# A change to a kernel

A Trainium2 kernel in raw Bass. Each change is traced through the code before it is run; then its result is given, and at the end why.

## The inputs

From the reference program:

~~~python
D_MODEL = 1024
BATCH = 1
SEQ = 256
DEPTH = 2
GRID_W = 64
CTX_LEN = 256
ATT_HEADS = 8
ATT_KV_HEADS = 2
ATT_HEAD_DIM = 64
ATT_GROUP = ATT_HEADS // ATT_KV_HEADS
WINDOW = 128
ATT_BLOCK = 128
ATT_SPAN = ATT_BLOCK + 2 * WINDOW
ROPE_THETA = 10000.0
ML_HEADS = 4
ML_QK_DIM = 64
ML_V_DIM = 128
ML_CHUNK = 64
ML_CONV = 5
GATE_CAP = 15.0
ATT_WIDTH = ATT_HEADS * ATT_HEAD_DIM
ATT_KV_WIDTH = ATT_KV_HEADS * ATT_HEAD_DIM
ML_QK_WIDTH = ML_HEADS * ML_QK_DIM
ML_WIDTH = ML_HEADS * ML_V_DIM
ML_GATES = 4 * ML_HEADS
MIX_WIDTH = ATT_WIDTH + ML_WIDTH
SPLIT_SIZES = (ATT_WIDTH, ATT_KV_WIDTH, ATT_KV_WIDTH, ML_QK_WIDTH, ML_QK_WIDTH, ML_WIDTH, ML_WIDTH, ML_GATES)
IN_WIDTH = ATT_WIDTH + 2 * ATT_KV_WIDTH + 2 * ML_QK_WIDTH + 2 * ML_WIDTH + ML_GATES
FFN_DIM = 2816
N_EXPERTS = 8
TOP_K = 2
EPS = 1e-6
HEAD_DIM = 64
N_MIX_HEADS = D_MODEL // HEAD_DIM
CONV_WIDTH = D_MODEL // 4
CONV_GROUPS = CONV_WIDTH // HEAD_DIM
RET_HEADS = (N_MIX_HEADS - CONV_GROUPS) // 2
def setup_inputs(seed=0):
    out = dict(first_inputs(seed))
    for name, value in second_inputs(seed + 1).items():
        if name != "x":
            out[name + "_2"] = value
    return out
def setup_inputs(seed=0):
    import zlib
    import numpy as np
    out = dict(_drawn_inputs(seed))
    spreads = {}
    factors = {'norm1_g': 3.488,
     'norm2_g': 3.143,
     'conv_b': 7.092,
     'attn_sink': 8.0,
     'g_att': 5.706,
     'g_ml': 7.583,
     'b_router': 8.0,
     'rel_bias_2': 5.198}
    for name, (base, spread) in spreads.items():
        noise = np.random.default_rng([zlib.crc32(name.encode()), seed]).standard_normal(out[name].shape)
        drawn = base * np.exp(spread * noise) if base else spread * noise
        out[name] = jnp.asarray(drawn.astype(out[name].dtype))
    for name, factor in factors.items():
        out[name] = (out[name] * factor).astype(out[name].dtype)
    return out
~~~

## The kernel

This version passes the check below. Parts that the changes do not touch are left out, as marked.

~~~python
import math
import numpy as np
import concourse.bass as bass
from concourse import mybir
from contextlib import ExitStack
F32 = mybir.dt.float32
F32R = mybir.dt.float32r
BF16 = mybir.dt.bfloat16
ALU = mybir.AluOpType
ACT = mybir.ActivationFunctionType
AX = mybir.AxisListType
RING = 4
# ... lines 13 to 19 left out
EPS = 1e-6
# ... lines 21 to 30 left out
    at, out = 0, {}
# ... lines 32 to 41 left out
    at, out = 0, {}
# ... lines 43 to 88 left out
    den = np.zeros((128, 4, 4))
# ... lines 90 to 128 left out
    def up(self, *keys, free=()):
        self.n += 1
        for k in keys:
            self.value[k] = self.n
        for t in free:
            self.value["free", t] = self.n
        return self.sem, 1
# ... lines 136 to 138 left out
    def at(self, *key):
        if self.known:
            return self.sem, self.value[key]
        return self.sem, 0
    def now(self):
        return self.sem, self.n
# ... lines 145 to 147 left out
    def wait_ge(self, sem, value):
        if self.seen.get(id(sem), 0) < value:
            self.seen[id(sem)] = value
            self.e.wait_ge(sem, value)
# ... lines 152 to 165 left out
def schedule():
# ... lines 167 to 188 left out
    for l in range(2):
# ... lines 190 to 223 left out
        for part in range(2):
# ... lines 225 to 263 left out
        else:
            out.append(("route",))
            for e_ in range(8):
                part = [("chosen", e_)]
# ... lines 268 to 360 left out
    for st in steps:
# ... lines 362 to 367 left out
        self.at, self.plan, self.held, self.n = {}, [], [], 0
        self.unit, self.units, self.stage_of, self.first, self.last = {}, [], [], {}, []
        used = SLOT
        stage, stretch = None, 0
        for st in single(steps):
# ... lines 373 to 402 left out
def build(nc, np_cols, nc_cols):
    ctx = ExitStack()
    steps = schedule()
    W = Stream(steps)
    with ctx:
        def sb(name, cols, dt=F32):
            return ctx.enter_context(nc.sbuf_tensor(name, [128, cols], dt))
        def sem(name):
            return ctx.enter_context(nc.semaphore(name))
        sums = Signal(sem("sums_done"))
        vec = Signal(sem("vector_done"))
# ... lines 414 to 432 left out
        with nc.sbuf_tensor("YSl", [128, 2048], F32R) as YSlt:
# ... lines 434 to 436 left out
        with nc.sbuf_tensor("XTr", [128, 8 * 512], F32R) as XTr:
            pass
        XT = sb("XT", 8 * 512)
        with nc.sbuf_tensor("HTr", [128, 8 * 512], F32R) as HTr:
            pass
        HT = sb("HT", 8 * 512)
# ... lines 443 to 449 left out
        def share(*tensors):
            with ExitStack() as part:
                return [part.enter_context(nc.sbuf_tensor(n_, [128, w_], d_)) for n_, w_, d_ in tensors]
        CROW, JUNK, arena = share(("CROW", 2048, F32), ("JUNK", 2048, BF16), ("arena", 24432, F32))
# ... lines 454 to 472 left out
        def par(name, i=0, w=1, rows=128):
            o = players[name][0] + i
            return PR[0:rows, o:o + w]
        def con(name, i=0, w=None, rows=128):
            o, full = clay[name]
            w = full if w is None else w
            o += i
            if o >= n_cs:
                return CD[0:rows, o - n_cs:o - n_cs + w]
            return CS[0:rows, o:o + w]
        def view(t, off, *dims):
            n = 1
            for d in dims:
                n *= d
            a = t[:, off:off + n]
            if len(dims) == 1:
                return a
            names = "abcd"[:len(dims)]
            return a.rearrange(f"p ({' '.join(names)}) -> p {' '.join(names)}",
                               **{names[i]: dims[i] for i in range(len(dims))})
        X = view(XT, 0, 8, 512)
        H = view(HT, 0, 8, 512)
        xs = slice(256, 512)
# ... lines 496 to 498 left out
        mrow = view(arena, 1024, 1024)[0:2, :]
        bstage = view(arena, 0, 384)
# ... lines 501 to 505 left out
            return view(MS, 32 * l + (0 if name == "n1g" else 16), 8, 2)
        Q = view(arena, 0, 4, 512)
        KZ = view(arena, 2048, 4, 512)
        V_A = view(arena, 4096, 4, 128)
# ... lines 510 to 535 stand in the diff
        AS = view(AS0, 0, 2, 512)
        GSH, GSL = view(GSH0, 0, 2, 512), view(GSL0, 0, 2, 512)
        HH, HL = view(HH0, 0, 8, 512), view(HTr, 0, 8, 512)
        rb = view(BIAS, 768, 128)
        toe = bass.AP(scratch.tensor, 127, [[383, 128], [128 * 384, 6], [1, 256]])
# ... lines 541 to 548 left out
        YA = view(HT, 2048, 8, 256)
# ... lines 550 to 578 left out
        def wap(piece, c=0, w=None):
            n, off, full = W.at[piece]
# ... lines 581 to 596 left out
        items = [(h, d, s) for h in range(4) for d in range(2) for s in ((0, 1, 2, 3), (1, 0, 3, 2))[d]]
        def ranges(l, d, s):
            t0 = 256 * l
            if d == 0:
                full = [(128 * (s + 1), 512)]
            elif s < 2:
                full = [(0, 128 * s), (256, 512)]
            else:
                full = [(256, 128 * s)]
            full = [(max(a, t0), e) for a, e in full if e > max(a, t0)]
            dg = 128 * s if 128 * s >= t0 else None
            merged = []
            for a, e in sorted(full + ([(dg, dg + 128)] if dg is not None else [])):
                if merged and merged[-1][1] == a:
                    merged[-1] = (merged[-1][0], e)
                else:
                    merged.append((a, e))
            return full, dg, merged
        bank, holder, prior = {}, {}, {}
# ... lines 616 to 622 left out
                if ("free", prior[tile]) in signal.value:
                    w.wait_ge(*signal.at("free", prior[tile]))
            return banks[bank[tile]]
        def take(w, tile):
            assign(tile)
            return cleared(w, tile)
        def give(*tiles):
            for t in tiles:
                order.append(bank[t])
        def psum(tile):
            return banks[bank.get(tile, 0)]
# ... lines 634 to 648 left out
        def tensor_program(e):
            w = Lane(e)
            def mm(out, lhsT, rhs, start, stop):
                return e.matmul(out, lhsT, rhs, start=start, stop=stop, skip_group_check=True)
# ... lines 653 to 662 left out
            def everywhere(tile, col, cols, offset=0, held=False):
                b = take(w, ("wide", tile))
                for n_, c in enumerate(cols):
                    o = offset + 128 * n_
                    i = mm(b[:, o:o + 128], TOK[:, col + c:col + c + 1].to_broadcast([128, 128]), con("I"), True, True)
                i.then_inc(*sums.up(("wide", tile)))
                if not held:
                    give(("wide", tile))
# ... lines 671 to 690 left out
            def by_halves(st, tile, dst, hi, lo, ready):
                pieces = st[2]
                done = 0
                for n_, p in enumerate(pieces):
                    u, wh, wl = unit(p[0])
                    w.wait_ge(*lo_ready.at(u))
                    for j in range(len(p[3])):
# ... lines 698 to 700 left out
                        first, last_ = k == 0, n_ == len(pieces) - 1 and j == len(p[3]) - 1
# ... lines 702 to 706 left out
            def attend(l, i):
                tiles = tiles1(l)
# ... lines 709 to 757 left out
            def beside(l, name):
# ... lines 759 to 774 left out
                elif name == "uc_mm":
                    b = take(w, ("uc", l))
                    w.wait_ge(*vec.at("u", l))
                    w.wait_ge(*pool.at("zr", l))
# ... lines 779 to 784 left out
            def join_part(l, m, ks):
                t0 = 256 * l
                tile = ("wo", l, m)
                for k in ks:
                    p = (tile, k)
                    w.wait_ge(*loaded(p))
                    if k < 4:
                        w.wait_ge(*vec.at("att_norm", l, k))
                    else:
                        w.wait_ge(*vec.at("cat", l, k - 4))
                    i = mm(psum(tile)[:, 0:512 - t0], wap(p), AT[:, k, t0:512] if k < 4 else H[:, k, t0:512], k == 0, k == 7)
                if ks[-1] == 7:
                    i.then_inc(*sums.up(tile))
                    give(tile)
            def memory(l):
# ... lines 800 to 819 stand in the diff
                        if i % 4 == 0:
                            nb = take(w, ("nb", l, i // 4))
                            w.wait_ge(*vec.at("nm", l))
                            mm(nb[:, t0:512], con("eh", 128 * h, 128), MX[:, d, t0:512], True,
                               True).then_inc(*sums.up(("nb", l, i // 4)))
                        b = take(w, ("ms", l, i))
                        cover = ranges(l, d, s)[2]
                        lo, hi = cover[0][0], cover[-1][1]
                        mm(b[:, lo:hi], KMZ[:, h, 128 * s:128 * s + 128], QM[:, h // 2, lo:hi], True,
                           True).then_inc(*sums.up(("ms", l, i)))
                    if 1 <= i < len(items) + 1:
                        give(("ms", l, i - 1))
                        if i % 4 == 0:
                            give(("nb", l, i // 4 - 1))
                    if i >= 2:
# ... lines 835 to 854 stand in the diff
                            w.wait_ge(*act.at("root", stat))
# ... lines 856 to 882 stand in the diff
                sums.note(("bar", "route"))
                tile = ("logits",)
                b = take(w, tile)
                for tb in range(2):
                    for k in range(8):
                        w.wait_ge(*act.at("n2", 1, k))
                        m = mm(b[:, 8 * tb:8 * tb + 8], H[:, k, 256 + 128 * tb:384 + 128 * tb], wr[:, k, :], k == 0, k == 7)
                m.then_inc(*sums.up(tile))
                for tb in range(2):
                    for hf in range(2):
                        b = take(w, ("htok", tb, hf))
                        for k in range(4):
                            m = e.transpose(b[:, 128 * k:128 * k + 128],
                                            H[:, 4 * hf + k, 256 + 128 * tb:384 + 128 * tb], con("I"))
# ... lines 897 to 899 left out
                tri, ones = con("tri"), con("one")
# ... lines 901 to 906 left out
                mm(b[0:1, 16:24], ones[:, 0:1], sel[:, 1, :], False, True).then_inc(*sums.up(("places",)))
# ... lines 908 to 1091 left out
            for st in steps:
# ... lines 1093 to 1166 left out
                elif kind == "vm":
                    _, l, part, tb = st
# ... lines 1169 to 1300 left out
        def scalar_program(e):
# ... lines 1302 to 1306 left out
            def apply(out, in_, func, bias=0.0, scale=1.0):
                return e.activation(out, in_, func, bias=bias, scale=scale)
# ... lines 1309 to 1328 left out
            def modulated(what, l, shift, name, t0, parts=False):
                for k in range(8):
                    w.wait_ge(*vec.at(what + "m", l, k))
                    for c, (u, v) in ((0, (256, 512)), (1, (0, 256))):
                        if u >= t0:
                            apply(H[:, k, u:v], H[:, k, u:v], ACT.Identity, bias=MD(l)[:, 8 * shift + k, c:c + 1],
                                  scale=MSV(l, name)[:, k, c:c + 1]).then_inc(*act.up((what, l, k)))
# ... lines 1336 to 1338 left out
            def evict(tile, out, in_, key=None):
                w.wait_ge(*sums.at(*tile))
                copy(out, in_).then_inc(*act.up(key or tile, free=[tile]))
            def attend(l, i):
                tiles = tiles1(l)
# ... lines 1344 to 1354 left out
                if i < n_t:
# ... lines 1356 to 1361 left out
                    e.activation(PB1[:, i % 3, 0:n], psum(("sc", l, i))[:, 0:n], ACT.Exp, bias=col[:, 2:3], scale=0.125,
                                 accum_out=col[:, 4:5]).then_inc(*act.up(("exp", l, i), free=[("sc", l, i)]))
                    apply(col[:, 3:4], par(f"sink{l}", h), ACT.Exp, bias=col[:, 2:3]).then_inc(*act.up(("sink", l, i)))
            def beside(l, name):
                t0 = 256 * l
                lf = LF[0:4, :, :]
                if name == "convs":
                    for j in range(4):
                        s0 = 0 if (j >= 2 or t0 == 0) else 1
                        lo = 256 * s0
                        bias = par(f"cb{l}", j)
                        w.wait_ge(*vec.at("conv", l, j))
                        if j < 2:
                            apply(QM[:, j, lo:512], cv[:, j, lo:512], ACT.Silu, bias=bias).then_inc(*act.up(("convs", l)))
                        else:
                            w.wait_ge(*pool.at("clear", l, 1))
                            for r in (0, 64):
                                h = 2 * (j - 2) + r // 64
                                apply(KMZ[r:r + 64, h, :], cv[r:r + 64, j, :], ACT.Silu,
                                      bias=bias[r:r + 64, :]).then_inc(*act.up(("convs", l)))
                elif name in ("g1", "g3"):
                    gi = int(name[1])
                    w.wait_ge(*pool.at("zr", l))
                    evict(("g", l, gi), LF[0:4, gi // 2, :], psum(("g", l, gi))[0:4, :])
                elif name == "lf_exp":
                    w.wait_ge(*act.at("g", l, 3))
                    apply(lf, lf, ACT.Exp, scale=-1.0).then_inc(*act.up(("lf_exp", l)))
                elif name == "lf_ln":
                    w.wait_ge(*act.at("lf_exp", l))
                    apply(lf, lf, ACT.Ln, bias=1.0).then_inc(*act.up(("lf_ln", l)))
                elif name == "em":
                    w.wait_ge(*vec.at("bcmx", l))
                    apply(BC[0:4, :, :], BC[0:4, :, :], ACT.Exp, scale=-1.0).then_inc(*act.up(("em", l)))
# ... lines 1395 to 1408 stand in the diff
                    ucol = UC[:, 16 * d + 4 * s + h:16 * d + 4 * s + h + 1]
                    nb = psum(("nb", l, j // 4))
                    w.wait_ge(*sums.at("nb", l, j // 4))
                    w.wait_ge(*vec.at("uc", l))
                    if j >= 2:
                        w.wait_ge(*vec.at("sw", l, j - 2))
                    if dg is not None:
                        w.wait_ge(*vec.at("diag", l, j))
                    for a, z in full:
                        apply(WT[:, j % 2, a:z], nb[:, a:z], ACT.Exp,
                              bias=ucol).then_inc(*act.up(("wt", l, j), free=[("nb", l, j // 4)]))
                    if dg is not None:
                        apply(WT[:, j % 2, dg:dg + 128], WT[:, j % 2, dg:dg + 128],
                              ACT.Exp).then_inc(*act.up(("wt", l, j)))
                    if j == 1:
                        squares(stat, lambda k: AT[:, k, t0:512], SQ1, 512 - t0, 4, lambda k: vec.at("av", l, 1, 3),
# ... lines 1425 to 1440 stand in the diff
                return fn(0)
            def picked(e_):
                for i in range(4):
                    w.wait_ge(*sums.at("pick", e_, i))
                    copy(HGh[:, 2 * i:2 * i + 2, :], psum(("pick", e_, i))[:, :].rearrange("p (d n) -> p d n", d=2)
                         ).then_inc(*act.up(("hgh", e_, i)))
            def sized(part, wide):
                for st in part:
# ... lines 1449 to 1451 left out
                    elif kind == "gate":
# ... lines 1453 to 1457 left out
                        halves(wide, lambda h: apply(ASE[:, h, 0:cw_], psum(("ab", e_, j, h))[:, 0:cw_], ACT.Silu)).then_inc(
# ... lines 1459 to 1481 left out
            def attend2(l, i):
# ... lines 1483 to 1490 left out
                if i < 12:
# ... lines 1492 to 1497 left out
                    e.activation(PB2[:, i % 3, 0:nk], SS[:, i % 3, 0:nk], ACT.Exp, bias=col[:, 2:3], scale=1.0,
                                 accum_out=col[:, 4:5]).then_inc(*act.up(("exp2", l, i)))
# ... lines 1500 to 1505 left out
            def norm(l, n):
# ... lines 1507 to 1512 left out
                for k in range(8):
                    w.wait_ge(*vec.at("scaled", l, n, k))
                    apply(X[:, k, xs], X[:, k, xs], ACT.Identity,
                          bias=par(f"l{n + 1}b{l}", k)).then_inc(*act.up(("normed", l, n, k)))
# ... lines 1517 to 1527 left out
            for st in steps:
# ... lines 1529 to 1554 left out
                elif kind == "evict":
# ... lines 1556 to 1564 left out
                    elif what == "gate":
                        w.wait_ge(*vec.at("bg", l))
                        w.wait_ge(*sums.at(*tile))
                        apply(GR[0:16, :], b[0:16, :], ACT.Tanh, bias=bg,
                              scale=1.0 / 15.0).then_inc(*act.up(tile, free=[tile]))
                    elif what == "cp":
                        j = tile[2]
                        u = t0 if j < 2 else 0
                        w.wait_ge(*pool.at("clear", l, 2))
                        w.wait_ge(*sums.at(*tile))
                        for si in ((0, 1) if u == 0 else (1,)):
                            copy(CP[:, j, 260 * si + 2:260 * si + 258],
                                 b[:, 256 * si - u:256 * si - u + 256]).then_inc(*act.up(tile, free=[tile]))
                    elif what == "om":
                        evict(tile, OM[:, tile[2], t0:512], b[:, 0:nT])
                elif kind == "swap":
                    b = psum(("swap", l))
                    w.wait_ge(*sums.at("swap", l))
                    w.wait_ge(*pool.at("clear", l, 0))
                    copy(KZ[64:128, 1, :], b[64:128, :]).then_inc(*act.up(("kz", l, 1)))
                    copy(KZ[0:64, 2, :], b[0:64, :]).then_inc(*act.up(("kz", l, 2), free=[("swap", l)]))
                elif kind == "tok":
                    l = st[1][1]
                    for tb in range(4):
                        evict(("va", l, tb), V_A[:, tb, :], psum(("va", l, tb))[:, 0:128])
# ... lines 1590 to 1596 stand in the diff
                    beside(l, st[2])
                elif kind == "gate_out":
                    t0 = 256 * l
                    for m in range(4):
                        w.wait_ge(*act.at("om", l, m))
                        apply(OM[:, m, t0:512], OM[:, m, t0:512], ACT.Sigmoid).then_inc(*act.up(("sig", l, m)))
                elif kind == "memory":
                    memory(l)
                elif kind == "ffn":
                    w.wait_ge(*sums.at("wo", 0, 7))
                    split_high(W.first["ffn"], UNITS)
# ... lines 1608 to 1725 left out
        def vector_program(e):
# ... lines 1727 to 1730 left out
            def tt(out, a, b, op):
                return e.tensor_tensor(out, a, b, op)
            def ts(out, a, s1, s2, op0, op1=None):
                if s2 is None:
                    return e.tensor_scalar(out, a, s1, None, op0)
                return e.tensor_scalar(out, a, s1, s2, op0, op1)
            def stt(out, a, s, b, op0, op1):
                return e.scalar_tensor_tensor(out=out, in0=a, scalar=s, in1=b, op0=op0, op1=op1)
# ... lines 1739 to 1762 left out
            def pump(l, m):
# ... lines 1764 to 1766 left out
                for c in range(2):
                    if junk[c]:
                        w.wait_ge(vec.sem, junk[c])
                    e.tensor_tensor_reduce(out=JUNK[:, 1024 * c:1024 * c + 1024], in0=wap(piece), in1=crow[:, c, :],
                                           scale=1.0, scalar=0.0, op0=ALU.mult, op1=ALU.add,
                                           accum_out=MD(l)[:, m, c:c + 1]).then_inc(*vec.up(piece))
# ... lines 1773 to 1783 left out
            def evict(tile, out, in_, key=None):
                w.wait_ge(*sums.at(*tile))
                e.tensor_copy(out, in_).then_inc(*vec.up(key or tile, free=[tile]))
# ... lines 1787 to 1802 left out
            def attend(l, i):
                tiles = tiles1(l)
# ... lines 1805 to 1822 left out
            def beside(l, name):
# ... lines 1824 to 1859 left out
                elif name == "u":
                    w.wait_ge(*vec.at("bc2", l))
                    tt(LF[0:4, :, :], ROW[0:4, :, :], BC[0:4, :, :], ALU.subtract).then_inc(*vec.up(("u", l)))
                elif name == "mx0":
                    w.wait_ge(*vec.at("u", l))
                    scan(MX[0:4, 0, :], LF[0:4, 0, :], LF[0:4, 0, :], 0.0, ALU.max, ALU.max).then_inc(*vec.up(("mx0", l)))
# ... lines 1866 to 1868 left out
                elif name == "mx2":
                    w.wait_ge(*vec.at("mx1", l))
                    scan(MX[0:4, 1, 256:512][:, ::-1], LF[0:4, 1, 256:512][:, ::-1], LF[0:4, 1, 256:512][:, ::-1],
                         MX[0:4, 1, 0:1], ALU.max, ALU.max).then_inc(*vec.up(("mx2", l)))
                elif name == "bcmx":
                    w.wait_ge(*vec.at("mx2", l))
                    tt(BC[0:4, :, :], BC[0:4, :, :], MX[0:4, :, :], ALU.add).then_inc(*vec.up(("bcmx", l)))
                elif name == "nm":
                    w.wait_ge(*vec.at("bcmx", l))
                    ts(MX[0:4, :, :], MX[0:4, :, :], -1.0, None, ALU.mult).then_inc(*vec.up(("nm", l)))
                elif name == "emt":
                    evict(("emt", l), EMT[:, 2 * l:4, :], psum(("emt", l))[:, 16 * l:32].rearrange("p (t c) -> p t c", c=8))
                elif name == "uc":
                    evict(("uc", l), UC, psum(("uc", l))[:, 0:32])
            def memory(l):
                t0 = 256 * l
                nT = 512 - t0
# ... lines 1886 to 1949 stand in the diff
                    if j == 2:
                        inverse(stat, 4 - 2 * l, 1.0 / 512.0, EPS)
                    for k in {5: (0, 1), 6: (2, 3)}.get(j, ()):
                        w.wait_ge(*sums.at("wide", stat))
                        stt(AT[:, k, t0:512], AT[:, k, t0:512], par(f"gatt{l}", k), psum(("wide", stat))[:, 0:nT], ALU.mult,
# ... lines 1955 to 1968 stand in the diff
                for c, (u_, v_) in ((0, (256, 512)), (1, (0, 256))):
                    if u_ >= lo:
                        stt(X[:, m, u_:v_], psum(tile)[:, u_ - lo:v_ - lo], MD(l)[:, 8 * chunk + m, c:c + 1], X[:, m, u_:v_],
                            ALU.mult, ALU.add).then_inc(*vec.up(key, free=[tile]))
            def route():
                inverse(("stat", 1, "n2g"), 2, 1.0 / 1024.0, EPS)
# ... lines 1975 to 1978 left out
                split_low(W.first["route"], UNITS)
                bro = par("br", 0, 8).unsqueeze(1).to_broadcast([128, 2, 8])
                pref = con("pref").unsqueeze(1).to_broadcast([128, 2, 8])
                w.wait_ge(*sums.at("logits"))
                tt(LG, psum(("logits",))[:, 0:16].rearrange("p (t e) -> p t e", e=8), bro,
                   ALU.add).then_inc(*vec.up(("logits",), free=[("logits",)]))
                def top(src, oneh, val, key):
# ... lines 1986 to 1988 left out
                    tt(tm, src, val[:, :, 0:1].to_broadcast([128, 2, 8]), ALU.is_equal).then_inc(*vec.up(key))
# ... lines 1990 to 2160 left out
            for st in steps:
# ... lines 2162 to 2183 left out
                elif kind == "rope":
# ... lines 2185 to 2188 left out
                    tt(TMP1[:, m % 2, 0:256], psum(tile)[:, 0:256], con("sin1"), ALU.mult).then_inc(
                        *vec.up(("turn1", l, m), free=[tile]))
                    tt(q, q, con("cos1"), ALU.mult).then_inc(*vec.up(("turn2", l, m)))
                    w.wait_ge(*vec.now())
                    tt(q, q, TMP1[:, m % 2, 0:256], ALU.add).then_inc(*vec.up(tile))
                elif kind == "swap":
                    w.wait_ge(*vec.at("rope", l, 4))
                    w.wait_ge(*pool.at("clear", l, 0))
                    e.tensor_copy(KZ[0:64, 0, :], KF[0:64, :]).then_inc(*vec.up(("kz", l, 0)))
                    e.tensor_copy(KZ[64:128, 3, :], KF[64:128, :]).then_inc(*vec.up(("kz", l, 3)))
                elif kind == "evict" and st[1][0] == "gate":
                    l = st[1][1]
                    ts(bg, par(f"bg{l}", 0, 1, 16), 1.0 / 15.0, None, ALU.mult).then_inc(*vec.up(("bg", l)))
                elif kind == "evict" and st[1][0] == "wo":
                    l, m = st[1][1], st[1][2]
                    w.wait_ge(*vec.at("gain", l, "n2g"))
                    residual(st[1], l, m, 2, 256 * l, ("wo", l, m))
# ... lines 2206 to 2212 stand in the diff
                    beside(l, st[2])
                elif kind == "memory":
                    memory(l)
                elif kind == "ffn":
                    split_low(W.first["ffn"], UNITS)
                    inverse(("stat", 0, "n2g"), 4, 1.0 / 1024.0, EPS)
                    normalised("n2", 0, 0)
                    for k in range(8):
                        w.wait_ge(*act.at("hh", k))
                        tt(HL[:, k, :], H[:, k, :], HH[:, k, :].bitcast(F32), ALU.subtract).then_inc(*vec.up(("hl", k)))
# ... lines 2223 to 2379 left out
                elif kind == "gate2":
# ... lines 2381 to 2385 left out
                    ts(y, AP_[:, i, 0:256], par(f"fcw{l}", 3 * m), None, ALU.mult).then_inc(*vec.up(("conv2", l, m)))
                    for j in range(1, 3):
                        w.wait_ge(*vec.now())
                        stt(y, AP_[:, i, j:j + 256], par(f"fcw{l}", 3 * m + j), y, ALU.mult,
                            ALU.add).then_inc(*vec.up(("conv2", l, m)))
# ... lines 2391 to 2394 left out
        def gpsimd_program(e):
            w = Lane(e)
            def clear(ap, *key):
                e.memset(ap, 0.0).then_inc(*pool.up(key))
            for st in single(steps):
                kind, l = st[0], st[1] if len(st) > 1 else None
                if kind == "mix":
                    if l == 1:
# ... lines 2403 to 2412 stand in the diff
                    e.dma_start(scratch[h], view(BIAS, 384 * (h % 2), 384)).then_inc(s_bias[h % 2], 16)
                elif kind == "ffn_gate" and l == 11:
                    w.wait_ge(s_bias[0], 48)
                    w.wait_ge(s_bias[1], 48)
                    e.dma_start(BI, toe).then_inc(s_bias[2], 16)
                elif kind == "block2":
# ... lines 2419 to 2423 left out
                    clear(arena2[:, 4608:6144], "clear2", l, 1)
                    clear(arena2[:, 768:2304], "clear2", l, 0)
                    clear(arena2[:, 7936:8456], "clear2", l, 2)
# ... lines 2427 to 2505 left out
def kernel(**inputs):
    import concourse.bacc as _bacc
    from concourse.bass_utils import run_bass_kernel_spmd as _run
    I = {k: np.ascontiguousarray(v) for k, v in inputs.items()}
# ... lines 2510 to 2524 left out
~~~

## The check

Each version is built for the chip and then run in the instruction-level simulator with its race detector on. The run must end, and the outputs must be finite and agree with the reference within bounds. A version can fail by a data race, a semaphore race, a deadlock, NaN or inf, wrong values, a read of memory that it has not written, or a refusal by the build. The simulator fills memory that was never written with NaN and refuses most reads of bytes that still belong to an earlier tile. The race detector takes semaphore waits and drains, with what follows from them, as order. Queue order serves between TensorE's matmuls and transposes, except in the row-tile case below; on another engine it does not order a compute instruction's write after an earlier compute instruction's read, whatever the distance. It also counts as data races, when nothing orders them, two engines on one PSUM bank and 32-partition quadrant, reads included; two matmuls from different row tiles of one tiling mode into one bank and quadrant; and two Pool instructions in which different Q7 cores both read or both write the same 16 partitions, the cores being counted from each operand's start partition. A wait on an engine's compute instruction covers its earlier compute instructions. Most reads of SBUF or PSUM bytes last written under another tensor's name are refused, padding included.

## Change 1, to the kernel above

~~~diff
--- before.py
+++ after.py
@@ -510,26 +510,26 @@
         OM = view(arena, 4608, 4, 512)
         QM = view(arena, 6656, 2, 512)
         KMZ = view(arena, 7680, 4, 512)
-        V_M = view(arena, 9728, 4, 512)
-        CP = view(arena, 11776, 4, 520)
-        ROW = view(arena, 11776, 2, 512)
+        V_M = view(arena, 9728, 4, 4, 129)
+        CP = view(arena, 11792, 4, 520)
+        ROW = view(arena, 11792, 2, 512)
         DEN, HRT, EMT = view(TOK, 8, 8, 4), view(TOK, 40, 4, 4), view(TOK, 56, 4, 8)
-        LF = view(arena, 12800, 2, 512)
-        BC = view(arena, 13824, 2, 512)
-        cv = view(arena, 14368, 4, 512)
-        TMP1 = view(arena, 14368, 2, 512)
-        MX = view(arena, 14848, 2, 512)
-        KF = view(arena, 15392, 512)
-        ON = view(arena, 15872, 512)
-        WT = view(arena, 15872, 2, 512)
-        GR = view(arena, 16640, 512)
+        LF = view(arena, 12816, 2, 512)
+        BC = view(arena, 13840, 2, 512)
+        cv = view(arena, 14384, 4, 512)
+        TMP1 = view(arena, 14384, 2, 512)
+        MX = view(arena, 14864, 2, 512)
+        KF = view(arena, 15408, 512)
+        ON = view(arena, 15888, 512)
+        WT = view(arena, 15888, 2, 512)
+        GR = view(arena, 16656, 512)
         SQ1 = view(arena, 17264, 2, 512)
         PB1 = view(arena, 18800, 3, 512)
         PT1 = view(arena, 20336, 2, 4, 256)
         AT = view(arena, 22384, 4, 512)
         SWR1 = view(arena, 0, 4, 512)
         HS = view(arena, 17264, 2, 512)
-        NUM = view(HT, 0, 2, 4, 512)
+        NT = view(HT, 0, 4, 512)
         UC = small[:, 128:160]
         bg = small[0:16, 24:25]
         G = view(G0, 0, NF, 512)
@@ -800,20 +800,13 @@
                 t0 = 256 * l
                 tbs = range(2 * l, 4)
                 stat = ("stat", l, "att")
-                def feedback(g):
-                    w.wait_ge(*vec.at("den", l, g))
-                    everywhere(("fb", l, g), 8, [4 * g + t for t in tbs], t0)
-                def squares_of(h):
-                    b = take(w, ("hs", l, h))
-                    w.wait_ge(*act.at("hs", l, h))
+                def turned(h):
+                    b = take(w, ("turned", l, h))
+                    w.wait_ge(*vec.at("scaled1", l, h))
                     for t in tbs:
-                        o = 128 * t - t0
-                        op = mm(b[:, t:t + 1], HS[:, h % 2, o:o + 128], con("one", 0, 1), t == tbs[0], t == 3)
-                    op.then_inc(*sums.up(("hs", l, h)))
-                    give(("hs", l, h))
-                def norm_of(h):
-                    w.wait_ge(*act.at("hroot", l, h))
-                    everywhere(("hn", l, h), 40, [4 * h + t for t in tbs], t0)
+                        op = e.transpose(b[:, 128 * t:128 * t + 128], NT[:, t, 128 * h:128 * h + 128], con("I"))
+                    op.then_inc(*sums.up(("turned", l, h)))
+                    give(("turned", l, h))
                 for i in range(len(items) + 2):
                     if i < len(items):
                         h, d, s = items[i]
@@ -835,20 +828,20 @@
                         j = i - 2
                         h, d, s = items[j]
                         g = j // 4
-                        tile, den = ("num", l, g), ("den", l, g)
+                        tiles = [("num", l, g, tp) for tp in range(l, 2)]
                         if j % 4 == 0:
-                            take(w, tile)
-                            take(w, den)
+                            for tile in tiles:
+                                take(w, tile)
+                            w.wait_ge(*pool.at("ones", l))
                         w.wait_ge(*vec.at("sw", l, j))
-                        for n_, (a, z) in enumerate(ranges(l, d, s)[2]):
-                            op = mm(psum(tile)[:, a:z], V_M[:, s, 128 * h:128 * h + 128], SWR1[:, j % 4, a:z],
-                                    j % 4 == 0 and n_ == 0, False)
-                            for t in range(a // 128, z // 128):
-                                op = mm(psum(den)[:, t:t + 1], SWR1[:, j % 4, 128 * t:128 * t + 128], con("one", 0, 1),
-                                        j % 4 == 0 and n_ == 0 and t == a // 128, False)
-                        op.then_inc(*sums.up(("mv", l, j), *([tile] if j % 4 == 3 else [])))
+                        blocks = [t for a, z in ranges(l, d, s)[2] for t in range(a // 128, z // 128)]
+                        for n_, t in enumerate(blocks):
+                            first = j % 4 == 0 and all(t_ // 2 != t // 2 for t_ in blocks[:n_])
+                            op = mm(psum(("num", l, g, t // 2))[:, 129 * (t % 2):129 * (t % 2) + 129],
+                                    SWR1[:, j % 4, 128 * t:128 * t + 128], V_M[:, s, h, :], first, False)
+                        op.then_inc(*sums.up(("mv", l, j), *([("num", l, g)] if j % 4 == 3 else [])))
                         if j % 4 == 3:
-                            give(tile, den)
+                            give(*tiles)
                         if i == 3:
                             moments(stat, 4, len(tbs), lambda k: SQ1[:, k % 2, :])
                         if i == 6:
@@ -856,27 +849,12 @@
                             everywhere(stat, 0, range(len(tbs)), held=True)
                         if i == 9:
                             give(("wide", stat))
-                        if j % 4 == 1 and j > 4:
-                            feedback(g - 1)
-                        if j % 8 == 4 and j > 8:
-                            squares_of(j // 8 - 1)
                 sums.note(("memory", l))
                 for m in range(4):
                     take(w, ("wo", l, m))
-                    if m == 0:
-                        join_part(l, 0, range(2))
-                        feedback(7)
-                        join_part(l, 0, range(2, 4))
-                    else:
-                        join_part(l, m, range(4))
-                    if m == 0:
-                        norm_of(0)
-                        norm_of(1)
-                    if m == 1:
-                        norm_of(2)
-                        squares_of(3)
-                    if m == 3:
-                        norm_of(3)
+                    join_part(l, m, range(4))
+                    for h in ((0, 1), (2,), (), (3,))[m]:
+                        turned(h)
             def route():
                 moments(("stat", 1, "n2g"), 8, 2, lambda k: SQ1[:, k % 2, :])
                 spread_root(("stat", 1, "n2g"), 2)
@@ -1395,14 +1373,24 @@
             def memory(l):
                 t0 = 256 * l
                 stat = ("stat", l, "att")
+                def first_of(h):
+                    g = 2 * h
+                    w.wait_ge(*vec.at("den", l, g))
+                    for t in range(2 * l, 4):
+                        tile = ("num", l, g, t // 2)
+                        apply(NT[:, t, 128 * h:128 * h + 128], psum(tile)[:, 129 * (t % 2):129 * (t % 2) + 128], ACT.Identity,
+                              scale=DEN[:, g, t:t + 1]).then_inc(*act.up(("first", l, h), free=[tile]))
                 def square_of(h):
                     w.wait_ge(*vec.at("both", l, h))
                     if h >= 2:
-                        w.wait_ge(*sums.at("hs", l, h - 2))
-                    apply(HS[:, h % 2, 0:512 - t0], NUM[:, 0, h, t0:512], ACT.Square).then_inc(*act.up(("hs", l, h)))
-                def root_of(h):
-                    w.wait_ge(*vec.at("hrecip", l, h))
-                    apply(HRT[:, h, 2 * l:4], HRT[:, h, 2 * l:4], ACT.Sqrt).then_inc(*act.up(("hroot", l, h)))
+                        w.wait_ge(*act.at("hs", l, h - 2))
+                    for t in range(2 * l, 4):
+                        e.activation(HS[:, h % 2, 128 * t:128 * t + 128], NT[:, t, 128 * h:128 * h + 128], ACT.Square, bias=0.0,
+                                     scale=1.0, accum_out=HRT[:, h, t:t + 1]).then_inc(*act.up(("hs", l, h)))
+                def root_of(h0, h1):
+                    w.wait_ge(*vec.at("hrecip", l, h1 - 1))
+                    apply(HRT[:, h0:h1, 2 * l:4], HRT[:, h0:h1, 2 * l:4],
+                          ACT.Sqrt).then_inc(*act.up(*[("hroot", l, h) for h in range(h0, h1)]))
                 for j in range(len(items)):
                     h, d, s = items[j]
                     full, dg, cover = ranges(l, d, s)
@@ -1425,16 +1413,13 @@
                                 sums.at("stat", l, "n1g"))
                     if j == 4:
                         root(stat, 4 - 2 * l)
-                    if j % 4 == 0 and j:
-                        g = j // 4 - 1
-                        evict(("num", l, g), NUM[:, g % 2, g // 2, t0:512], psum(("num", l, g))[:, t0:512])
+                    if j % 8 == 5:
+                        first_of(j // 8)
                     if j % 8 == 2 and j > 8:
                         square_of(j // 8 - 1)
-                evict(("num", l, 7), NUM[:, 1, 3, t0:512], psum(("num", l, 7))[:, t0:512])
-                for h in range(3):
-                    root_of(h)
+                root_of(0, 3)
                 square_of(3)
-                root_of(3)
+                root_of(3, 4)
             def halves(wide, fn):
                 if wide:
                     fn(1)
@@ -1590,7 +1575,7 @@
                 elif kind == "vm":
                     _, l, part, tb = st
                     if tb % 2 == 0:
-                        evict(st, V_M[:, tb, 256 * part:256 * part + 256], psum(st)[:, 0:256])
+                        evict(st, V_M[:, tb, 2 * part:2 * part + 2, 0:128], psum(st)[:, 0:256].rearrange("p (h c) -> p h c", h=2))
                 elif kind == "att":
                     attend(l, st[2])
                 elif kind == "rest":
@@ -1886,64 +1871,64 @@
                 stat = ("stat", l, "att")
                 def denominator(g):
                     h, d = g // 2, g % 2
-                    r = DEN[:, g, 2 * l:4]
                     w.wait_ge(*sums.at("num", l, g))
-                    total = psum(("den", l, g))[:, 2 * l:4]
-                    ts(r, total, -1.0, None, ALU.mult).then_inc(*vec.up(("minus", l, g)))
+                    w.wait_ge(*vec.at("emt", l))
+                    parts = [(slice(2 * tp, 2 * tp + 2),
+                              psum(("num", l, g, tp))[:, 0:258].rearrange("p (t c) -> p t c", c=129)[:, :, 128]) for tp in range(l, 2)]
+                    for ts_, total in parts:
+                        stt(DEN[:, g, ts_], total, -1.0, EMT[:, ts_, 4 * d + h], ALU.mult,
+                            ALU.max).then_inc(*vec.up(("floor", l, g)))
                     w.wait_ge(*vec.now())
-                    stt(r, total, 1.0, r, ALU.mult, ALU.max).then_inc(*vec.up(("abs", l, g), free=[("den", l, g)]))
+                    for ts_, total in parts:
+                        tt(DEN[:, g, ts_], total, DEN[:, g, ts_], ALU.max).then_inc(*vec.up(("size", l, g)))
                     w.wait_ge(*vec.now())
-                    w.wait_ge(*vec.at("emt", l))
-                    tt(r, r, EMT[:, 2 * l:4, 4 * d + h], ALU.max).then_inc(*vec.up(("floor", l, g)))
-                    w.wait_ge(*vec.now())
-                    e.reciprocal(r, r).then_inc(*vec.up(("den", l, g)))
-                def divided(g):
-                    h, d = g // 2, g % 2
-                    wide = ("wide", ("fb", l, g))
-                    w.wait_ge(*sums.at(*wide))
-                    w.wait_ge(*act.at("num", l, g))
-                    tt(NUM[:, d, h, t0:512], NUM[:, d, h, t0:512], psum(wide)[:, t0:512],
-                       ALU.mult).then_inc(*vec.up(("fb", l, g), free=[wide]))
-                    if d:
-                        w.wait_ge(*vec.now())
-                        tt(NUM[:, 0, h, t0:512], NUM[:, 0, h, t0:512], NUM[:, 1, h, t0:512],
-                           ALU.add).then_inc(*vec.up(("both", l, h)))
+                    e.reciprocal(DEN[:, g, 2 * l:4], DEN[:, g, 2 * l:4]).then_inc(*vec.up(("den", l, g)))
+                def second_of(h):
+                    g = 2 * h + 1
+                    w.wait_ge(*act.at("first", l, h))
+                    w.wait_ge(*vec.at("den", l, g))
+                    for t in range(2 * l, 4):
+                        tile = ("num", l, g, t // 2)
+                        nt = NT[:, t, 128 * h:128 * h + 128]
+                        stt(nt, psum(tile)[:, 129 * (t % 2):129 * (t % 2) + 128], DEN[:, g, t:t + 1], nt, ALU.mult,
+                            ALU.add).then_inc(*vec.up(("both", l, h), free=[tile]))
                 def inverse_of(h):
                     r = HRT[:, h, 2 * l:4]
-                    w.wait_ge(*sums.at("hs", l, h))
-                    ts(r, psum(("hs", l, h))[:, 2 * l:4], 1.0 / 128.0, EPS, ALU.mult,
-                       ALU.add).then_inc(*vec.up(("hsm", l, h), free=[("hs", l, h)]))
+                    w.wait_ge(*act.at("hs", l, h))
+                    ts(r, r, 1.0 / 128.0, EPS, ALU.mult, ALU.add).then_inc(*vec.up(("hsm", l, h)))
                     w.wait_ge(*vec.now())
                     e.reciprocal(r, r).then_inc(*vec.up(("hrecip", l, h)))
+                def scaled(h):
+                    nt = NT[:, 2 * l:4, 128 * h:128 * h + 128]
+                    w.wait_ge(*act.at("hroot", l, h))
+                    tt(nt, nt, HRT[:, h, 2 * l:4].unsqueeze(2).to_broadcast([128, 4 - 2 * l, 128]),
+                       ALU.mult).then_inc(*vec.up(("scaled1", l, h)))
                 def gated(h):
-                    wide = ("wide", ("hn", l, h))
-                    w.wait_ge(*sums.at(*wide))
-                    stt(NUM[:, 0, h, t0:512], NUM[:, 0, h, t0:512], par(f"gml{l}", h), psum(wide)[:, t0:512], ALU.mult,
-                        ALU.mult).then_inc(*vec.up(("hn", l, h), free=[wide]))
-                    w.wait_ge(*vec.now())
+                    tile = ("turned", l, h)
+                    w.wait_ge(*sums.at(*tile))
                     w.wait_ge(*act.at("sig", l, h))
-                    tt(H[:, 4 + h, t0:512], NUM[:, 0, h, t0:512], OM[:, h, t0:512], ALU.mult).then_inc(*vec.up(("cat", l, h)))
-                for i in range(1, len(items) + 2):
-                    if i < len(items) + 1:
-                        j = i - 1
-                        h, d, s = items[j]
-                        full, dg, cover = ranges(l, d, s)
+                    stt(H[:, 4 + h, t0:512], psum(tile)[:, t0:512], par(f"gml{l}", h), OM[:, h, t0:512], ALU.mult,
+                        ALU.mult).then_inc(*vec.up(("cat", l, h), free=[tile]))
+                for i in range(len(items) + 2):
+                    if i < len(items):
+                        h, d, s = items[i]
+                        dg = ranges(l, d, s)[1]
                         ucol = UC[:, 16 * d + 4 * s + h:16 * d + 4 * s + h + 1]
                         if dg is not None:
-                            w.wait_ge(*sums.at("nb", l, j // 4))
+                            w.wait_ge(*sums.at("nb", l, i // 4))
                             w.wait_ge(*vec.at("uc", l))
-                            if j % 4:
-                                w.wait_ge(*act.at("wt", l, j - 1))
-                            if j >= 2:
-                                w.wait_ge(*vec.at("sw", l, j - 2))
-                            stt(WT[:, j % 2, dg:dg + 128], psum(("nb", l, j // 4))[:, dg:dg + 128], ucol,
+                            if i >= 2:
+                                w.wait_ge(*vec.at("sw", l, i - 2))
+                            stt(WT[:, i % 2, dg:dg + 128], psum(("nb", l, i // 4))[:, dg:dg + 128], ucol,
                                 con("mf" if d == 0 else "mb"), ALU.add,
-                                ALU.add).then_inc(*vec.up(("diag", l, j), free=[("nb", l, j // 4)]))
+                                ALU.add).then_inc(*vec.up(("diag", l, i), free=[("nb", l, i // 4)]))
+                    if 1 <= i < len(items) + 1:
+                        j = i - 1
                         w.wait_ge(*sums.at("ms", l, j))
                         w.wait_ge(*act.at("wt", l, j))
                         if j >= 4:
                             w.wait_ge(*sums.at("mv", l, j - 4))
-                        for a, z in cover:
+                        for a, z in ranges(l, *items[j][1:])[2]:
                             stt(SWR1[:, j % 4, a:z], psum(("ms", l, j))[:, a:z], 0.125, WT[:, j % 2, a:z], ALU.mult,
                                 ALU.mult).then_inc(*vec.up(("sw", l, j), free=[("ms", l, j)]))
                     j = i - 2
@@ -1955,14 +1940,17 @@
                             ALU.mult).then_inc(*vec.up(("att_norm", l, k), free=[("wide", stat)]))
                     if j >= 0 and j % 4 == 3:
                         denominator(j // 4)
-                    if j > 4 and j % 4 == 1:
-                        divided(j // 4 - 1)
-                    if j > 8 and j % 8 == 6:
+                    if j > 0 and j % 8 == 0:
+                        second_of(j // 8 - 1)
+                    if j > 8 and j % 8 == 3:
                         inverse_of(j // 8 - 1)
-                divided(7)
+                second_of(3)
+                for h in range(3):
+                    scaled(h)
+                inverse_of(3)
                 for h in range(3):
                     gated(h)
-                inverse_of(3)
+                scaled(3)
                 gated(3)
             def residual(tile, l, m, chunk, lo, key):
                 w.wait_ge(*sums.at(*tile))
@@ -2206,7 +2194,7 @@
                 elif kind == "vm":
                     _, l, part, tb = st
                     if tb % 2:
-                        evict(st, V_M[:, tb, 256 * part:256 * part + 256], psum(st)[:, 0:256])
+                        evict(st, V_M[:, tb, 2 * part:2 * part + 2, 0:128], psum(st)[:, 0:256].rearrange("p (h c) -> p h c", h=2))
                 elif kind == "att":
                     attend(l, st[2])
                 elif kind == "rest":
@@ -2403,10 +2391,11 @@
                         w.wait_ge(*sums.at("stat", 1, "n1g"))
                     clear(arena[:, 2048:4096], "clear", l, 0)
                     clear(arena[:, 7680:9728], "clear", l, 1)
-                    clear(arena[:, 11776:13856], "clear", l, 2)
+                    clear(arena[:, 11792:13872], "clear", l, 2)
+                    e.memset(V_M[:, :, :, 128:129], 1.0).then_inc(*pool.up(("ones", l)))
                 elif kind == "rest" and st[2] == "zr":
                     w.wait_ge(*act.at("convs", l))
-                    clear(arena[:, 11776:15872], "zr", l)
+                    clear(arena[:, 11792:15888], "zr", l)
                 elif kind == "ffn_gate" and 5 <= l < 11:
                     h = l - 5
                     w.wait_ge(*vec.at("relc", h))
~~~

### Trace

1. The hunks, in order.
- Layout: `V_M` becomes [4,4,129], 2064 columns at 9728..11792; `CP`, `ROW`, `LF`, `BC`, `cv`, `TMP1`, `MX`, `KF`, `ON`, `WT`, `GR` move up 16; `NUM` gives way to `NT` in `HT[0:2048]`.
- TensorE `memory`: `feedback`, `squares_of`, `norm_of` go; `turned(h)` transposes `NT` into a bank ("turned", l, h).
- TensorE value matmuls: `SWR1` becomes stationary, `V_M[:, s, h, :]` moving, output 129 wide into ("num", l, g, tp); new wait on pool "ones".
- TensorE tail: `join_part` then `turned`.
- ScalarE: new `first_of`; `square_of` uses `accum_out=HRT`; `root_of(h0, h1)`.
- ScalarE loop: the "num" evicts go; `first_of` at j%8==5.
- ScalarE and VectorE "vm" evicts write the strided `V_M`.
- VectorE: new `denominator`, `second_of`, `inverse_of`, `scaled`, `gated`; the diag `stt` moves one trip earlier, indexed by i, and the wait `act.at("wt", l, j - 1)` is gone.
- VectorE loop triggers and tail reordered.
- Pool: clears shift 16; memset of the ones column.

2. Do the shifted views overlap? 9728+2064 = 11792, where `CP` starts. `WT` ends at 15888+1024 = 16912 and `GR` at 16656+512 = 17168, below the unmoved `SQ1` at 17264. The "zr" clear 11792:15888 ends where `WT` begins, and "clear" 2 covers 2080 = 4×520 columns of `CP`. The layout holds.

3. Accumulation flags in the num banks. For l=0, d=0, s=0: full (128,512), dg=0, blocks 0,1,2,3; `first` is true at t=0 and t=2, one per bank; t=1 and t=3 find cleared bits and overwrite columns 129..258. For d=1, s=1: full (0,128),(256,512), dg=128, again 0..3. For l=1, d=0, s=0 and d=1, s=1: (256,512), blocks 2,3, bank tp=1 only. Every block is written on trip j%4==0, so later trips add. This is the idiom the Trainium skill's page "PSUM — Partial Sum Buffer" allows: the start flag only on the first matmul in the bank, groups on disjoint columns. 258 columns fit in 512.

4. Who writes the ones column before its read? `e.memset(V_M[:, :, :, 128:129], 1.0)` increments pool "ones"; TensorE waits `pool.at("ones", l)` at j%4==0. The evicts write only columns 0:128 of each group of 129, disjoint bytes in SBUF. For l=1 the memset follows `w.wait_ge(*sums.at("stat", 1, "n1g"))`, a TensorE wait that covers the earlier layer-0 reads. Covered.

5. The ("nb", l, g) bank has two readers: VectorE's diag `stt` reads `psum(("nb", l, i // 4))[:, dg:dg + 128]`, and ScalarE's `apply(WT[:, j % 2, a:z], nb[:, a:z], ACT.Exp, ...)` reads the full ranges. Both span 128 partitions. Before the change, diag j waited `act.at("wt", l, j - 1)` when j%4 was nonzero, and ScalarE item j waited `vec.at("diag", l, j)`; the two reads alternated. Does anything still order diag i against ScalarE item i-1?

6. Run l=0, items 0..3 = (h0, d0, s=0..3), all on bank ("nb", 0, 0).
- VectorE trip i=0: diag 0 reads nb[0:128] after `sums.at("nb", 0, 0)` and `vec.at("uc", 0)`. No sw part.
- ScalarE j=0: waits nb, uc, diag 0, then reads nb[128:512], incrementing ("wt", 0, 0).
- VectorE trip i=1: dg=128. Its waits are nb, uc; the `sw` wait needs i>=2. It reads nb[128:256] at once. The wait `act.at("wt", l, j)` with j=0 stands after this `stt` in the same trip, so it cannot order it.
- In the other direction, ScalarE j=0 waits only on diag 0, whose semaphore value is below that of diag 1.

So diag 1 on VectorE and the item-0 Exp on ScalarE read one bank and the same quadrants with no order between them, and both become ready as soon as diag 0 ends. The same PSUM page states that a ScalarE read with a VectorE read on one bank and quadrant collides, even at disjoint columns, and the check counts it as a data race.

7. A middle and a last trip. At i=2, `vec.at("sw", l, 0)` implies wt 0 only; ScalarE item 1 reads nb[256:512] unordered against diag 2 at nb[256:384]. At i=4 the bank changes to ("nb", 0, 1), so no clash with item 3, whose full list is empty anyway. At i=31 (d=1, s=2, dg=256) diag 31 waits sw 29, while ScalarE item 30 (s=3, full (256,384)) reads ("nb", 0, 7). The pair repeats in every group.

8. `WT` slots after the move: diag i writes `WT[:, i % 2]` after `vec.at("sw", l, i - 2)`, the last reader of that slot, which itself waited wt i-2. ScalarE item i-1 works in the other slot. No SBUF hazard here.

9. The num banks, two engines. `denominator(g)` reads column 128 on VectorE; `first_of` reads the same banks only after `vec.at("den", l, g)`. For odd g only VectorE reads. Frees come from `first_of` (act) and `second_of` (vec); the lines of `cleared` that wait on them are partly left out. Each `stt` and `tt` there has one PSUM tensor input.

10. Does the new timing deadlock? VectorE den 0 is issued at i=5, after sw 4, and needs ("num", 0, 0) from TensorE j=3, which needs sw 3. ScalarE `first_of(0)` at j=5 needs den 0. `second_of(0)` at i=10 needs first 0 and den 1 (i=9). `square_of(0)` at ScalarE j=10 needs "both" 0 from i=10, whose sw 9 needs wt 9. `inverse_of(0)` at i=13 needs hs 0. Tail: inverse 2 at i=29, root(0,3), scaled 0..2, turned, gated; second 3, hs 3, hrecip 3, hroot 3, scaled 3, turned 3. These waits form no cycle. The bank rotation in `assign` is left out, so pressure from two num banks per group cannot be counted.

11. Values and remaining accesses. max(total, max(-total, EMT)) equals the old max(|total|, EMT). `NT` columns 128h are read by `turned(h)` after "scaled1", which follows "hroot" and so the Square reads. `gated` writes `H[:, 4 + h]` at `HT` 2048 and up, clear of `NT`. `HS` slot reuse waits `act.at("hs", l, h - 2)`. `HRT` is written by `accum_out` before `inverse_of` reads it under `act.at("hs")`.

12. Weighing. The arithmetic, layout and waits of the num path close. The dropped wait leaves two engines unordered on the nb bank from VectorE trip i=1 of layer 0, before any value matmul of `memory` has run, on every schedule, since no semaphore chain links the pair. A bank-pressure deadlock is only possible and would come later. The forecast is a data race, a PSUM bank conflict between diag 1 and ScalarE's item-0 Exp.

Verdict before the run: it fails with a data race (chance of passing: 4 in 100).

### Result

The version failed with a data race.

~~~text
PsumBankConflict: PSUM bank conflict (core 0): Activation READ(bank7) and the earlier DVE READ(bank7) both use PSUM bank 7, partitions 0-31, and nothing orders them: the earlier instruction is DVE instruction #446 and engine Activation is only synchronized with DVE instructions through #445.
Prior Instruction I-22851 : DVE TensorScalarPtr out=[dt.float32@arena_set+16528:[[24432, 128], [1, 128]]] in=[dt.float32@bank7_set+128:[[512, 128], [1, 128]], dt.float32@small_set+132:[[256, 128], [1, 1]], dt.float32@consts_set+1952:[[3242, 128], [1, 128]]] op0=AluOpType.add reverse0=False op1=AluOpType.add reverse1=False apply_transpose=False is_tensor_scalar_addr=False is_scalar_tensor_tensor=True is_tensor_tensor_scan=False negate_second_output=False  update:S[vector_done]++1
Current Instruction I-29394 : ACT Activation wait:S[vector_done]>=361 out=[dt.float32@arena_set+16016:[[24432, 128], [1, 384]]] in=[dt.float32@bank7_set+128:[[512, 128], [1, 384]], dt.float32@small_set+128:[[256, 128], [1, 1]], 1, 0] func=ActivationFunctionType.Exp  update:S[scalar_done]++1
~~~

## Trying a fix

Step 6 found this fault. DVE #446 is diag 1: `small_set+132` is its `ucol`, `arena_set+16528` is `WT[:, 1, 128:256]`. The Activation, output `arena_set+16016`, is item 0's Exp, ordered only through #445. The repair restores the dropped wait on ("wt", l, i - 1).

~~~diff
--- before.py
+++ after.py
@@ -1920,4 +1920,6 @@
                             if i >= 2:
                                 w.wait_ge(*vec.at("sw", l, i - 2))
+                            if i % 4:
+                                w.wait_ge(*act.at("wt", l, i - 1))
                             stt(WT[:, i % 2, dg:dg + 128], psum(("nb", l, i // 4))[:, dg:dg + 128], ucol,
                                 con("mf" if d == 0 else "mb"), ALU.add,
~~~

Diag i now reads the nb bank only after ScalarE item i - 1, and item i still waits for diag i. At i % 4 == 0 the bank changes and the previous item reads no nb columns. The same trip already waited for ("wt", l, i - 1) before its sw product, so the wait only moves ahead and closes no cycle. The remaining risk is a second fault in the new num, HRT or turned path that the early stop hid. Chance of passing: 82 in 100.

The patched version passed the check.

The run confirms the patch in the simulator; the patched version was not run on a chip. It cures the fault, with a little more order than needed: ("wt", l, i - 1) also counts item i - 1's second Exp, on its own `WT` block, which reads no PSUM. The overlap of diag i with that Exp is given up; diag i still precedes the sw product of item i - 1. The code shows no other place to mend.

## Why change 1 failed

Before the change, `if j % 4: w.wait_ge(*act.at("wt", l, j - 1))` held VectorE's diag `stt` back until ScalarE had read the same ("nb", l, g) bank, and ScalarE's wait on ("diag", l, j) gave the other direction.

The rule is in the check and in the Trainium skill's page "PSUM — Partial Sum Buffer": two engines on one bank and quadrant collide, read against read included.

By that page a chip is harmed too when the reads overlap: a collision error and mostly wrong data for the readers (not run here).

The trace in hindsight. The forecast was right. Steps 5 and 6 decided it: they found the dropped wait and named the pair that the message reports.

Step 9 rested on the left-out lines of `cleared` and step 10 on the left-out `assign`; both said so. The patched version differs only by the one wait, and its simulator run ended with no deadlock from two num banks per group and no reported race on their reuse. The pairs of step 7 were not reported, since the run stopped at the first; the same wait covers them. The trace named no second fault, and the patched run showed none.

To carry over. When an instruction that reads or writes a PSUM bank is moved or loses a wait, list every other engine's access to the same bank and quadrant, reads included, and find the order of each pair, through a wait or a chain of waits, in one direction or the other; a wait placed after the moved instruction on its own engine does not hold it back.
